# A change to a kernel

A Trainium2 kernel in raw Bass. Each change is traced through the code before it is run; then its result is given, and at the end why.

## The inputs

From the reference program:

~~~python
D_MODEL = 1024
BATCH = 1
SEQ = 256
DEPTH = 1
SSD_HEADS = 16
SSD_HEAD_DIM = 64
SSD_INNER = SSD_HEADS * SSD_HEAD_DIM
SSD_GROUPS = 2
SSD_STATE = 128
SSD_CONV = 4
SSD_CHUNK = 128
CONV_CH = SSD_INNER + 2 * SSD_GROUPS * SSD_STATE
SB_HEADS = 8
SB_HEAD_DIM = 64
SB_INNER = SB_HEADS * SB_HEAD_DIM
SB_BLOCK = 128
N_BRANCH = 2
MEM_LEN = 256
XA_HEADS = 4
XA_HEAD_DIM = 128
XA_INNER = XA_HEADS * XA_HEAD_DIM
N_EXPERTS = 32
TOP_K = 4
D_FF = D_MODEL
SWIGLU_LIMIT = 7.0
SWIGLU_ALPHA = 1.702
MOE_BLOCK = 256
EPS = 1e-6
SPLIT_Z = SSD_INNER
SPLIT_XBC = SPLIT_Z + CONV_CH
SPLIT_DT = SPLIT_XBC + SSD_HEADS
SPLIT_Q = SPLIT_DT + SB_INNER
SPLIT_K = SPLIT_Q + SB_INNER
SPLIT_V = SPLIT_K + SB_INNER
N_IN = SPLIT_V + N_BRANCH * D_MODEL
kernel_name = "hybrid_ssd_stickbreak_moe_block"
~~~

The reference program's inputs, by name, type and shape:

~~~text
x: float32 [1, 256, 1024]
mem: float32 [1, 256, 1024]
g_mix: float32 [1, 1024]
w_in: float32 [1, 1024, 6160]
conv_w: float32 [1, 4, 1536]
conv_b: float32 [1, 1536]
dt_bias: float32 [1, 16]
a_log: float32 [1, 16]
d_skip: float32 [1, 16]
g_ssd: float32 [1, 1024]
w_ssd_out: float32 [1, 1024, 1024]
w_sb_out: float32 [1, 512, 1024]
w_out: float32 [1, 1024, 1024]
g_xattn: float32 [1, 1024]
g_mem: float32 [1, 1024]
w_xq: float32 [1, 1024, 512]
w_xkv: float32 [1, 1024, 1024]
w_xo: float32 [1, 512, 1024]
g_moe: float32 [1, 1024]
w_router: float32 [1, 1024, 32]
b_router: float32 [1, 32]
w_gu: float32 [1, 32, 1024, 2048]
b_gu: float32 [1, 32, 2048]
w_down: float32 [1, 32, 1024, 1024]
b_down: float32 [1, 32, 1024]
g_final: float32 [1024]
~~~

## The kernel

This version passes the check below. Parts that the changes do not touch are left out, as marked.

~~~python
from contextlib import ExitStack
import numpy as np
import concourse.bass as bass
from concourse import mybir
F32 = mybir.dt.float32
F32R = mybir.dt.float32r
BF16 = mybir.dt.bfloat16
U32 = mybir.dt.uint32
I32 = mybir.dt.int32
ALU = mybir.AluOpType
ACT = mybir.ActivationFunctionType
AX = mybir.AxisListType
P = 128
D = 1024
T = 256
TB = T // P
KD = D // P
# ... lines 18 to 24 left out
NE, TOPK, FF = 32, 4, 1024
# ... lines 26 to 35 left out
SLOTS = 64
GE = 4
# ... lines 38 to 41 left out
TABW = (GROUPS + 1) * GE
PAIRS = 10
# ... lines 44 to 63 left out
for _n, _s in enumerate(STRIPES):
    FIRST.setdefault(_s[0], _n)
CHUNKS = [(n, c) for n, st in enumerate(STRIPES) for c in range(st[3] // 4)]
CHUNKS.remove((FIRST["xv"], 1))
CHUNKS.insert(CHUNKS.index((FIRST["xq"], 1)) + 1, (FIRST["xv"], 1))
CHUNK_AT = {c: i for i, c in enumerate(CHUNKS)}
FRONT_CH = len(CHUNKS)
EMPTIED = sorted(range(len(STRIPES)), key=lambda n: CHUNK_AT[(n, STRIPES[n][3] // 4 - 1)])
def emptied(n):
    if STRIPES[n][0] == "xbc":
        return "conv", 4 * (n + 1)
    before = EMPTIED[:EMPTIED.index(n) + 1]
    return STRIPES[n][5], sum(STRIPES[i][5] == STRIPES[n][5] and STRIPES[i][0] != "xbc" for i in before)
# ... lines 77 to 86 left out
def filled(m):
    return 16 * sum(slot(i) == slot(m) for i in range(m + 1))
# ... lines 89 to 117 left out
ONCE = PAIRS
GATHERED_IN = {3: (0, 2, 4, 6), **{n: (2 * (n % GE),) for n in range(GE, NE - GE)}}
GATHERS_BY = {n: GE + sum(len(GATHERED_IN.get(i, ())) for i in range(n + 1)) for n in range(NE)}
TURNED_IN = 6
BIASED_IN = (29, 30)
FIN_IN = (28, 29)
EARLY = [(0, 3), (1, 0), (1, 1), (0, 2), (0, 0), (1, 2), (1, 3)]
# ... lines 125 to 130 stand in the diff
    return HALVED <= quad <= LAST_WHOLE
def pair_sem(m):
    return home(m) - home(m) % 2 if whole(m // 2) else home(m)
# ... lines 134 to 147 stand in the diff
SQUARED = {"x": 1, "y": 5, "mem": 7, "h1": 8, "h2a": 9, "h2b": 10, "final0": 11, "final1": 12}
ROW_MIX, ROW_XATTN, ROW_MEM, ROW_SSD = 0, KD, 2 * KD, 3 * KD
ROW_CW = 4 * KD
ROW_CB = ROW_CW + CONV * NCB
ROW_FIN = ROW_CB + NCB
ROWS = ROW_FIN + KD
NO_LOGIT, TAKEN = -3.0e38, -3.2e38
def build(nc, x, mem, g_mix, w_in, conv_w, conv_b, dt_bias, a_log, d_skip, g_ssd, w_ssd_out,
# ... lines 156 to 160 left out
    with ctx:
        def sb(name, shape, dt=F32):
            return ctx.enter_context(nc.sbuf_tensor(name, shape, dt))
        def sem(name):
            return ctx.enter_context(nc.semaphore(name))
# ... lines 166 to 210 left out
        iota_s = sb("iota_s", [P, SLOTS])
# ... lines 212 to 218 left out
        top8 = sb("top8", [P, TB, 8])
        rsm = sb("rsm", [P, 8])
        xas = sb("xas", [P, 3, 2 * H_XA])
        mask = sb("mask", [P, TB, NE], BF16)
        ones_b = sb("ones_b", [P, P], BF16)
        strict_b = sb("strict_b", [P, P], BF16)
# ... lines 225 to 271 left out
        rankx, gatex = (junk_t[:, i * TB * TABW:(i + 1) * TB * TABW].rearrange("p (b e) -> p b e", b=TB)
# ... lines 273 to 281 left out
        xgT = [xs[:].rearrange("p b d -> p (b d)").rearrange("p (k s) -> p k s", k=KD),
# ... lines 283 to 292 left out
        onehot = scr[:, 0, :].rearrange("p (b e s) -> p b e s", b=TB, e=GE)
        onehot_r = nc.alloc_sbuf_tensor_at("onehot_r", [P, TB, GE, SLOTS], F32R, offset=aligned_of["scr"])
# ... lines 295 to 297 left out
        sel = scr[:, 3, 0:GE * SLOTS].rearrange("p (e s) -> p e s", e=GE)
# ... lines 299 to 310 left out
        def main_pair(m):
            return once[:, :, :] if m == ONCE else pair_home(home(m))
        def main_full(m):
            return once_in if m == ONCE else pair_full[pair_sem(m)]
        def quadrant(i):
            return slice(NE * i, NE * i + NE)
        ps = ctx.enter_context(nc.psum_tensor("ps", [P, 8, 512], F32))
        x_in, prm_in, dtw_in, mem_in, late_in, moe_in = map(
            sem, ("x_in", "prm_in", "dtw_in", "mem_in", "late_in", "moe_in"))
        fin_done, fin_out = sem("fin_done"), sem("fin_out")
        slot_full = [sem(f"slot_full{i}") for i in range(RING_SPLIT)]
        pair_full = [sem(f"pair_full{i}") for i in range(PAIRS)]
        over_full = [sem(f"over_full{i}") for i in range(OLD_PAIRS)]
        chunk_used = sem("chunk_used")
        consts = sem("consts")
        sq_done = sem("sq_done")
        rstd, mean_sq = sem("rstd"), sem("mean_sq")
        hi_ready, xhi_ready, xlo_ready = sem("hi_ready"), sem("xhi_ready"), sem("xlo_ready")
        lo_ready = {"dve": sem("lo_ready_dve"), "pool": sem("lo_ready_pool")}
        normed, normed_act, sq_dve = sem("normed"), sem("normed_act"), sem("sq_dve")
        tr_done = sem("tr_done")
        x_hi, x_hi_dve, x_lo, y_hi, y_lo, m_hi, m_lo, h_hi, h_lo = map(
            sem, ("x_hi", "x_hi_dve", "x_lo", "y_hi", "y_lo", "m_hi", "m_lo", "h_hi", "h_lo"))
        table_in = sem("table_in")
        pt_done, pcol_ready = sem("pt_done"), sem("pcol_ready")
        tap_out, conv_done, silu_done = sem("tap_out"), sem("conv_done"), sem("silu_done")
        stripe_out = {"act": sem("stripe_out_act"), "dve": sem("stripe_out_dve"), "conv": conv_done}
        dt_hi, dt_lo, dt_chan, dt_taken = map(sem, ("dt_hi", "dt_lo", "dt_chan", "dt_taken"))
        dt_proj, dt_raw, dt_log, a_ready, da_ready, d_lo_ready = map(
            sem, ("dt_proj", "dt_raw", "dt_log", "a_ready", "da_ready", "d_lo_ready"))
        cs_done, cs_exp, cb_done, cbm_ready = map(sem, ("cs_done", "cs_exp", "cb_done", "cbm_ready"))
        xs_tr, xs_out, xdt_ready = sem("xs_tr"), sem("xs_out"), sem("xdt_ready")
        d_ready, seg_done, e_ready, g_ready, ydiag = map(
            sem, ("d_ready", "seg_done", "e_ready", "g_ready", "ydiag"))
        y_taken = sem("y_taken")
        xw_ready, st_done, st_out, yoff_done, yoff_taken = map(
            sem, ("xw_ready", "st_done", "st_out", "yoff_done", "yoff_taken"))
        silu_z, gate_sig, y_full = sem("silu_z"), sem("gate_sig"), sem("y_full")
        sb_lg, sb_log, sb_sp, sb_acc, sb_min, sb_w, sb_wm, sb_o, sb_out = map(
            sem, ("sb_lg", "sb_log", "sb_sp", "sb_acc", "sb_min", "sb_w", "sb_wm", "sb_o", "sb_out"))
        xa_lg, xa_max, xa_exp, xa_prob, xa_tr, xa_trout, xa_o, xa_oout, xa_olo = map(
# ... lines 352 to 359 stand in the diff
        ht_done, ht_out, at_done, at_out, yb_ready, comb_done, y_done, yb_last, up_ready, \
            gatehot_made, sel_ready = map(
# ... lines 362 to 371 stand in the diff
            eng.wait_ge(slot_full[slot(m)], filled(m))
            for k in tiles:
                eng.wait_ge(hi_ready, hi_count(m, k))
                c = slice(k * SW, (k + 1) * SW)
                ops.tensor_tensor(w_lo[:, m % SPLIT, c], ring_slot(m)[:, c], w_hi[:, m % SPLIT, c],
                                  ALU.subtract).then_inc(lo_ready[name], 1)
        def overflow_cond(eng):
            eng.wait_ge(rk_ready, 2)
            return eng.value_load(cnt_i[0:1, 0:1], min_val=0, max_val=T) > SLOTS
        @block.sync
        def _(sp_):
            def gate_up_rows(e, quad):
                src = w_gu[0, bass.ds(e, 1), quad * 4 * P:(quad + 1) * 4 * P, :]
                return src.rearrange("e (p k) n -> p (e k) n", p=P)
            def fetch_gate_up(w, e, c, full):
                sp_.dma_start(w, gate_up_rows(e, c // 2)[:, 2 * (c % 2):2 * (c % 2) + 2, :]).then_inc(full, 16)
            def fetch_quad(m, e, c):
                sp_.dma_start(quad_home(m // 2 % QUADS), gate_up_rows(e, c // 2)).then_inc(main_full(m), 16)
# ... lines 390 to 397 left out
            def fetch_down_quad(m, e):
                sp_.dma_start(quad_home(m // 2 % QUADS).rearrange("p a (k n) -> p (a k) n", k=2),
                              w_down[0, bass.ds(e, 1), :, :].rearrange("e (p k) n -> p (e k) n", p=P)
                              ).then_inc(main_full(m), 16)
            def first_free(q):
# ... lines 403 to 406 left out
                elif r == 1 and not late:
# ... lines 408 to 410 left out
                elif r == KV_QUAD and not late:
# ... lines 412 to 414 left out
                elif r == KV_QUAD:
                    sp_.wait_ge(stripe_out["dve"], emptied(FIRST["sb_out"] + 2)[1])
                elif r != SPARE_QUAD:
# ... lines 418 to 426 left out
            for m, (n, c) in enumerate(CHUNKS):
# ... lines 428 to 434 left out
                if m == RING_SPLIT - 1:
                    sp_.dma_start(w_dt[:], w_in[0, :, COL_DT:COL_Q].rearrange("(k p) n -> p k n", p=P)
                                  ).then_inc(dtw_in, 16)
                    for i, vec in enumerate((dt_bias, a_log, d_skip)):
# ... lines 439 to 449 left out
                if m == CHUNK_AT[(FIRST["xk"], 0)]:
                    fetch_down(main_pair(dn_at(0, 0)), 0, 0, main_full(dn_at(0, 0)))
                if m == CHUNK_AT[(FIRST["xk"], 1)]:
                    sp_.wait_ge(sb_o, 4)
                    for i in range(4):
                        sp_.dma_start(bgu[quadrant(i), :], b_gu[0, :, i * SW:(i + 1) * SW]).then_inc(moe_in, 16)
                if m == CHUNK_AT[(FIRST["xv"], 0)]:
                    sp_.wait_ge(chunk_used, products_done(FIRST["sb_out"] + 2))
                    fetch_down(main_pair(dn_at(0, 1)), 0, 1, main_full(dn_at(0, 1)))
                if m == CHUNK_AT[(FIRST["xq"], 0)]:
                    first_free(1)
                    fetch_gate_up(main_pair(1), 0, 1, main_full(1))
            def pair_free(m):
                if m < dn_at(0, 0):
                    first_free(home(m))
                elif m == ONCE:
                    sp_.wait_ge(seeded, TB)
                    sp_.wait_ge(tr_done, 4 * TR_H2 + 4)
# ... lines 468 to 473 stand in the diff
                fetch_gate_up(main_pair(m), n, c, main_full(m))
            for n in range(2, NE + 1):
# ... lines 476 to 482 stand in the diff
                            pair_free(m)
                            fetch_quad(m, n, c)
                if n == NE - 3:
# ... lines 486 to 492 stand in the diff
                        if not whole(m // 2):
                            pair_free(m)
                            fetch_down(main_pair(m), n - 1, c, main_full(m),
                                       tail_full if m == MAIN_PR - 1 else None)
                        elif c == 0:
                            pair_free(m)
# ... lines 499 to 509 left out
            with sp_.If(overflow_cond(sp_)):
                sp_.wait_ge(chunk_used, FRONT_CH + MAIN_PR)
                with sp_.Fori(0, NPASS - 1) as p_:
                    with sp_.Fori(0, NIT) as g:
                        overflow_pairs(p_ * NIT + g, g)
# ... lines 515 to 519 left out
        def _(pool):
            def root(name, c0, cols, width, dve_sums=0):
# ... lines 522 to 525 left out
                nc.gpsimd.tensor_scalar(s, s, 1.0 / width, EPS, ALU.mult, ALU.add).then_inc(mean_sq, 1)
# ... lines 527 to 541 left out
            nc.gpsimd.iota(iota_s[:], pattern=[[1, SLOTS]], base=1, channel_multiplier=0,
# ... lines 543 to 545 left out
            low_part(pool, nc.gpsimd, "pool", 0, tiles=range(LO_HALF, KT))
# ... lines 547 to 549 left out
            nc.gpsimd.tensor_tensor(wr[:], wr[:], gmoe[:].unsqueeze(2).broadcast_to([P, KD, NE]),
                                    ALU.mult).then_inc(wr_ready, 1)
            pool.wait_ge(wr_ready, 1)
            for i in range(4):
# ... lines 554 to 556 left out
                nc.gpsimd.tensor_copy(identx[quadrant(i), 0:NPASS * NE].rearrange("p (a e) -> p a e", e=NE),
                                      one.unsqueeze(1).broadcast_to([NE, NPASS, NE])).then_inc(consts, 1)
# ... lines 559 to 561 left out
            nc.gpsimd.tensor_copy(ones_b[:], ones[:]).then_inc(consts, 1)
            nc.gpsimd.tensor_copy(strict_b[:], u_strict[:]).then_inc(consts, 1)
# ... lines 564 to 585 left out
        def _(pe):
# ... lines 587 to 609 left out
            def channel_products(n, src, c, b0, tiles):
# ... lines 611 to 614 left out
                for cb in range(4):
                    if n == FIRST["xq"] and c == 1 and cb == 2:
                        i.then_inc(xq_half, 1)
                    for k in range(4):
                        if cb == 0:
                            if tiles is not None:
                                pe.wait_ge(tiles, 4 * c + k + 1)
# ... lines 622 to 628 left out
            def first_products(c, b0, passes):
                m = CHUNK_AT[(0, c)]
                for q in (0, 2, 1):
                    w, a = passes[q]
                    for k in range(4):
# ... lines 634 to 641 left out
                        for cb in range(4):
                            i = mm(ps[:, b0 + cb // 2, (cb % 2) * T:(cb % 2 + 1) * T],
                                   w[:, k, cb * P:(cb + 1) * P], a[:, t, :],
                                   start=(t == 0 and q == 0 and cb % 2 == 0), stop=(t == KD - 1 and q == 1),
                                   skip_group_check=True)
# ... lines 647 to 661 left out
            def token_products(n, src, c, b0, tiles, blocks=range(TB), middle=None):
                passes = pairs(CHUNK_AT[(n, c)], src)
                for b in blocks:
# ... lines 665 to 667 left out
                    for k in range(4):
                        if middle is not None and k == 3:
                            middle()
                        if b == 0:
                            if tiles is not None:
                                pe.wait_ge(tiles, 4 * c + k + 1)
# ... lines 674 to 698 left out
            def ones_products(times, bank=2):
                for _ in range(times):
                    mm(ps[:, bank, 0:P], ones[:], ones[:], start=True, stop=True)
# ... lines 702 to 707 left out
            pe.wait_ge(normed_act, 1)
# ... lines 709 to 802 left out
            def sb_logits(i):
# ... lines 804 to 810 left out
                for e in range(2):
                    r = slice(64 * e, 64 * e + 64)
                    mm(ps[:, b0 + e, 0:T], kT[r, i, 0:P], qT[r, i, :], start=True, stop=False,
                       skip_group_check=True)
                    j = mm(ps[:, b0 + e, T:SBC], kT[r, i, P:T], qT[r, i, P:T], start=False, stop=False,
                           skip_group_check=True)
                j.then_inc(sb_lg, 1)
            def sb_stay(i):
                b0 = 4 + 2 * (i % 2)
                for e in range(2):
# ... lines 821 to 823 left out
                    mm(ps[:, b0 + e, T:SBC], nl_incl, s[:, T:SBC], start=False, stop=False,
                       skip_group_check=True)
                    j = mm(ps[:, b0 + e, P:T], nones, s[:, T:SBC], start=False, stop=True,
                           skip_group_check=True)
                j.then_inc(sb_acc, 1)
            def sb_values(i):
                b0 = 4 + 2 * (i % 2)
                for e in range(2):
# ... lines 832 to 834 left out
                    mm(o[:, 0:T], v[:, 0, hd * DH:(hd + 1) * DH], wsb[i % 2][:, e, 0:T], start=True, stop=False,
                       skip_group_check=True)
# ... lines 837 to 877 left out
            stripe(FIRST["xk"], memT2, parts=(1,), tiles=m_lo)
# ... lines 879 to 886 left out
            stripe(FIRST["xq"], xT, tiles=h_lo)
            for hd in range(H_XA):
                if hd == 0:
                    pe.wait_ge(xq_out, 1)
                elif hd == 2:
# ... lines 892 to 917 left out
            def h_transposes(half, b, bank):
                for k in range(4):
                    i = nc.tensor.transpose(ps[:, bank, k * P:(k + 1) * P], pair_rows(h)[:, b, half, k, :], ident[:])
# ... lines 921 to 937 left out
            pe.wait_ge(h2_added, 2)
            pe.wait_ge(h2_dve, 1)
            h_transposes(1, 1, H2_BANKS[1])
            pe.wait_ge(h2_dve, 2)
            router(1, 0).then_inc(rt_done, 1)
# ... lines 943 to 962 stand in the diff
                    for b in range(TB):
                        hot = onehot_r[:, b, :, :].rearrange("p e s -> p (e s)")
# ... lines 965 to 980 stand in the diff
                pe.wait_ge(gather_out, k0 // 2 - 1)
                bank = 7 - k0 // 2 % 2
                for k in range(2):
                    c = slice((k0 - 4 + k) * P, (k0 - 3 + k) * P)
                    for b in range(TB):
                        mm(ps[:, bank, k * T:(k + 1) * T], back_hi[:, b, c], first_hot[:, b, :],
                           start=(b == 0), stop=False)
                        i = mm(ps[:, bank, k * T:(k + 1) * T], back_lo[:, b, c], first_hot[:, b, :],
# ... lines 989 to 995 stand in the diff
                    for half in range(2):
                        t = mm(ps[quadrant(half), 6, b * P:(b + 1) * P], gate_d[:, b, :], ident[:],
                               start=True, stop=True)
                t.then_inc(rk_done, 1)
            def combine(done=comb_done, each=False, hot=hotT):
                for b in range(TB):
                    if b and each:
                        i.then_inc(done, 1)
                    for half in range(2):
                        r = slice(64 * half, 64 * half + 64)
                        i = mm(ps[:, 2 * b + half, :], hot[r, b, :], yb[r, :], start=False, stop=False,
                               skip_group_check=True)
                i.then_inc(done, 1)
            def down_bias(b):
                for half in range(2):
                    mm(ps[:, 2 * b + half, :], gateT[quadrant(half), b, :], bdn[quadrant(half), :],
                       start=False, stop=False, skip_group_check=True)
            def final_gain(half):
                for c in range(4):
                    g = pcol[:, ROW_FIN + 4 * half + c:ROW_FIN + 4 * half + c + 1].broadcast_to([P, P])
                    i = mm(ps[:, 7, c * P:(c + 1) * P], g, ident[:], start=True, stop=True)
                i.then_inc(fin_done, 1)
            def gate_up(j, homes, with_gathers=False, between=None):
                xg = xgT[j // GE]
                for k in range(KD):
                    if with_gathers and k % 2 == 0:
# ... lines 1022 to 1025 left out
                    w = gu[:, k % 2, :]
                    for q in range(2):
                        for half in range(2):
                            i = mm(ps[64 * half:64 * half + 64, 4 + q, :],
                                   xg[:, k, (j % GE) * SLOTS:(j % GE + 1) * SLOTS],
                                   w[:, q * FF + half * 512:q * FF + half * 512 + 512],
# ... lines 1032 to 1037 stand in the diff
                    if between is not None and k == 3:
                        between()
            def down(homes, tail=False, between=None, turned=actT):
                for k in range(FF // P):
                    if between is not None and k == 4:
                        between()
# ... lines 1044 to 1047 left out
                    if tail and k == FF // P - 2:
                        pe.wait_ge(tail_full, 16)
                    for half in range(2):
                        i = mm(ps[64 * half:64 * half + 64, 6, :], turned[:, k, :],
                               w[:, k % 4, half * 512:(half + 1) * 512],
                               start=(k == 0), stop=(k == FF // P - 1), skip_group_check=True)
                    if k % 4 == 3:
                        i.then_inc(chunk_used, 1)
            def main_home(m):
                return main_full(m), pair_filled(m), main_pair(m)
            def turn_hot(j, bank=6):
                for b in range(TB):
                    i = nc.tensor.transpose(ps[:, bank, b * P:(b + 1) * P],
# ... lines 1061 to 1067 left out
                               start=True, stop=True)
                i.then_inc(at_done, 1)
            def turn_first():
                pe.wait_ge(act_ready, 1)
                turn_act()
                turn_hot(0)
# ... lines 1074 to 1080 stand in the diff
                        between=turn_first if n == 1 else None)
                if n == 0:
                    pe.wait_ge(gu_read, 1)
                    bias(1)
                    continue
                pe.wait_ge(at_out, n)
                ks = GATHERED_IN.get(n, ())
                if n == GE - 1 or ks and n % GE == 0:
                    pe.wait_ge(hot_ready, n // GE + 2)
# ... lines 1090 to 1101 left out
                    turn_hot(NE - 1, 4)
                down(lambda c, n=n: main_home(dn_at(n - 1, c)),
                     between=turn_last if n == NE - 1 else second_gather if len(ks) > 1 else None)
                if len(ks) > 2:
                    pe.wait_ge(gather_out, GATHERS_BY[n - 1] + 2)
                    gather(ks[2])
# ... lines 1108 to 1114 stand in the diff
                        pe.wait_ge(sel_ready, n // GE + 2)
                    pe.wait_ge(gu_read, n + 1)
                    bias((n + 1) % GE)
                if n == 1:
                    pe.wait_ge(seeded, TB)
                pe.wait_ge(yb_ready, n + 1)
# ... lines 1121 to 1134 left out
                if n == TURNED_IN:
                    pe.wait_ge(gt_out, 1)
                    pe.wait_ge(rk_ready, 1)
# ... lines 1138 to 1141 left out
            def overflow_experts(it):
# ... lines 1143 to 1145 left out
                for j in range(BODY):
# ... lines 1147 to 1150 left out
                    if j % GE == 0:
                        pe.wait_ge(hot_ready, it * 2 + (NIT * 2 + j // GE + 2))
# ... lines 1153 to 1162 left out
                    bias((j + 1) % GE)
# ... lines 1164 to 1166 left out
            with pe.If(overflow_cond(pe)):
                pe.wait_ge(hot_kept, 1)
                pe.wait_ge(hot_ready, NE // GE + 1)
# ... lines 1170 to 1175 left out
                bias(0)
                with pe.Fori(0, NPASS - 1) as p_:
                    with pe.Fori(0, NIT) as g:
                        overflow_experts(p_ * NIT + g)
# ... lines 1180 to 1184 left out
                pe.wait_ge(hot_kept, 2)
# ... lines 1186 to 1188 left out
        def _(act):
            af = nc.scalar.activation
            count = [0]
            def step(ins):
                count[0] += 1
                ins.then_inc(act_step, 1)
                act.wait_ge(act_step, count[0])
# ... lines 1196 to 1209 left out
            def normalise(dst, src, c0, rstds):
                act.wait_ge(rstd, rstds)
                af(dst[:, 0], src[:, 0], ACT.Copy, scale=ss[:, c0:c0 + 1]).then_inc(normed_act, 1)
# ... lines 1213 to 1229 left out
            af(rsm[:, 0:4], mhalf[:], ACT.Square).then_inc(table_in, 1)
# ... lines 1231 to 1270 left out
            af(dt4[:, 3], dt4[:, 2], ACT.Ln, bias=1.0).then_inc(dt_log, 1)
# ... lines 1272 to 1325 left out
            def sb_softplus(pair):
# ... lines 1327 to 1340 left out
                for i in pair:
                    af(sp[i % 2], sp[i % 2], ACT.Ln, bias=1.0).then_inc(sb_log, 1)
# ... lines 1343 to 1397 left out
            for hd in range(H_XA):
                act.wait_ge(xa_max, hd + 1)
                for b in range(TB):
                    u = 2 * hd + b
                    af(prob[:, u, :], ps[:, 4 + hd, b * T:(b + 1) * T], ACT.Exp, bias=xas[:, 0, u:u + 1],
# ... lines 1403 to 1411 left out
            def h2_copy(half, b, bank, nth):
                act.wait_ge(tr_done, 4 * TR_H2 + nth)
                af(nT[:, 4 * half:4 * half + 4, b * P:(b + 1) * P], ps[:, bank, :].rearrange("p (k t) -> p k t", k=4),
                   ACT.Copy).then_inc(h2_act, 1)
            def norm_block(b):
                act.wait_ge(rstd, 5 + b)
                af(paired(hn2)[:, b], pair_rows(h)[:, b], ACT.Copy, scale=ss[:, 10 + b:11 + b]).then_inc(normed_act, 1)
# ... lines 1419 to 1425 left out
            h2_copy(1, 1, H2_BANKS[1], 4)
            norm_block(1)
            for b in range(TB):
                af(ps[:, 2 * b:2 * b + 2, :].rearrange("p a d -> p (a d)"), h[:, b], ACT.Copy).then_inc(seeded, 1)
            act.wait_ge(normed_act, 3)
# ... lines 1431 to 1439 stand in the diff
                af(sg, gl, ACT.Sigmoid, scale=ALPHA).then_inc(sg_ready, 1)
            def take_hot(n, dst=hotT, bank=6):
                act.wait_ge(ht_done, n + 1)
                af(dst.rearrange("p b t -> p (b t)"), ps[:, bank, 0:2 * P], ACT.Copy).then_inc(ht_out, 1)
            def take_act(n, dst=actT):
# ... lines 1445 to 1450 left out
            for n in range(NE):
                gate(n)
                if n in FIN_IN:
                    take_gain(n - FIN_IN[0])
                if n == 2:
                    act.wait_ge(chunk_used, FRONT_CH + ONCE + 1)
# ... lines 1457 to 1463 stand in the diff
                    take_hot(n)
                else:
                    take_act(n, actT_last)
                    take_hot(n, hotT_last, 4)
            with act.If(overflow_cond(act)):
                act.wait_ge(comb_done, NE - 1)
                act.wait_ge(ht_out, NE)
                af(hotT, hotT_last, ACT.Copy).then_inc(hot_kept, 1)
                with act.Fori(1, NPASS) as p_:
                    with act.Fori(0, NIT) as g:
                        for j in range(BODY):
                            n = (p_ * NIT + g) * BODY + j
# ... lines 1476 to 1480 left out
                af(hotT_last, hotT, ACT.Copy).then_inc(hot_kept, 1)
# ... lines 1482 to 1487 left out
        def _(dve):
            V = nc.vector
            count = [0]
            def step(ins):
                count[0] += 1
                ins.then_inc(dve_step, 1)
                dve.wait_ge(dve_step, count[0])
            def squares(dst, src, c0):
                V.tensor_tensor_reduce(out=dst[:, 1, :], in0=src[:, 1, :], in1=src[:, 1, :], scale=1.0, scalar=0.0,
                                       op0=ALU.mult, op1=ALU.add,
                                       accum_out=ss[:, c0 + 1:c0 + 2]).then_inc(sq_dve, 1)
            def normalise(dst, src, c0, blocks=(1,)):
                for b in blocks:
                    V.tensor_scalar(dst[:, b], src[:, b], ss[:, c0 + b:c0 + b + 1], None,
                                    ALU.mult).then_inc(normed, 1)
# ... lines 1503 to 1510 left out
            def low_tiles(lo, hi, gain, quarters, high, ready, first=0):
                for j in quarters:
                    dve.wait_ge(high, 2 * (j - first) + 2)
                    for k in (2 * j, 2 * j + 1):
                        V.scalar_tensor_tensor(out=lo[:, k, :], in0=ps[:, K_BANK[j], k % 2 * T:(k % 2 + 1) * T],
                                               scalar=gain[:, k:k + 1], in1=hi[:, k, :], op0=ALU.mult,
                                               op1=ALU.subtract).then_inc(ready, 1)
            dve.wait_ge(tr_done, 1)
            for k in range(2):
                V.tensor_scalar(xT_hi[:, k, :], ps[:, K_BANK[0], k * T:(k + 1) * T], g_mix_k[:, k:k + 1], None,
                                ALU.mult).then_inc(x_hi_dve, 1)
            low_tiles(xT_lo, xT_hi, g_mix_k, (0,), x_hi_dve, x_lo)
            low_part(dve, V, "dve", 0, tiles=range(LO_HALF))
# ... lines 1524 to 1549 left out
            V.tensor_tensor(dt4[:, 0], ps[:, 4, 0:32].rearrange("p (b h) -> p b h", b=TB), per_head(0),
                            ALU.add).then_inc(dt_raw, 1)
            dve.wait_ge(dt_raw, 1)
            V.scalar_tensor_tensor(out=dt4[:, 1], in0=dt4[:, 0], scalar=-1.0, in1=dt4[:, 0],
                                   op0=ALU.mult, op1=ALU.max).then_inc(dt_raw, 1)
# ... lines 1555 to 1558 left out
            V.scalar_tensor_tensor(out=dt4[:, 5], in0=dt4[:, 4], scalar=-1.0, in1=per_head(1),
                                   op0=ALU.mult, op1=ALU.mult).then_inc(da_ready, 1)
# ... lines 1561 to 1565 left out
            def d_factor(j):
# ... lines 1567 to 1569 left out
                V.tensor_tensor(dfac_hi[:, j % 2, :].rearrange("p (h l) -> p h l", h=4),
                                u_incl.unsqueeze(1).broadcast_to([P, 4, P]),
                                dt4[:, 5, b, 4 * q:4 * q + 4].unsqueeze(2).broadcast_to([P, 4, P]),
                                ALU.mult).then_inc(d_ready, 1)
            def g_factor(j):
# ... lines 1575 to 1578 left out
                V.tensor_tensor(gfac[:, j % 2, :].rearrange("p (h l) -> p h l", h=4),
                                efac[:, j % 2, :].rearrange("p (h l) -> p h l", h=4),
                                cbm[:, b * GRP + q // 2, :].unsqueeze(1).broadcast_to([P, 4, P]),
                                ALU.mult).then_inc(g_ready, 1)
# ... lines 1583 to 1586 left out
            V.tensor_tensor(cbm[:], ps[:, 5, :].rearrange("p (c l) -> p c l", c=4),
                            u_incl.unsqueeze(1).broadcast_to([P, 4, P]), ALU.mult).then_inc(cbm_ready, 1)
# ... lines 1589 to 1602 left out
            def take_y(b, half):
                dve.wait_ge(ydiag, 4 * b + 2 * half + 2)
                yy = xs[:, b, half * 512:(half + 1) * 512]
                V.tensor_tensor(yy, ps[:, 4 + half, :], yy, ALU.add).then_inc(y_taken, 1)
# ... lines 1607 to 1623 left out
            V.tensor_tensor(xw.rearrange("p (h d) -> p h d", d=PD), xdt[:, 0, :].rearrange("p (h d) -> p h d", d=PD),
                            heads(dt4[:, 7, 0, :]), ALU.mult).then_inc(xw_ready, 1)
# ... lines 1626 to 1632 left out
            V.tensor_tensor(yo, ps[:, 6:8, :].rearrange("p a (h d) -> p (a h) d", d=PD), heads(dt4[:, 6, 1, :]),
                            ALU.mult).then_inc(yoff_taken, 1)
# ... lines 1635 to 1640 left out
            def sb_softplus(i):
# ... lines 1642 to 1645 left out
                V.tensor_tensor(a, a, keep, ALU.mult).then_inc(sb_sp, 1)
                V.tensor_tensor(b, b, keep, ALU.mult).then_inc(sb_sp, 1)
# ... lines 1648 to 1653 left out
            def sb_mask(i):
                dve.wait_ge(sb_w, i + 1)
                a, b = diag(wsb[i % 2])
                V.tensor_tensor(a, a, keep, ALU.mult).then_inc(sb_wm, 1)
                V.tensor_tensor(b, b, keep, ALU.mult).then_inc(sb_wm, 1)
# ... lines 1659 to 1668 left out
            V.tensor_tensor(xs[:], xs[:], z, ALU.mult).then_inc(y_full, 1)
# ... lines 1670 to 1676 left out
            for b in range(TB):
                step(V.tensor_scalar(xs[:, b, 0:512], xs[:, b, 0:512], ss[:, 4 + 2 * b:5 + 2 * b], None, ALU.mult))
                V.tensor_scalar(xs[:, b, 512:], xs[:, b, 512:], ss[:, 5 + 2 * b:6 + 2 * b], None,
                                ALU.mult).then_inc(normed, 1)
# ... lines 1681 to 1694 left out
            for n in range(2):
# ... lines 1696 to 1698 left out
                V.tensor_tensor(merged[:, :, c], ps[:, 2 * (s % 2):2 * (s % 2) + 2, :], gates[:, :, c],
                                ALU.mult).then_inc(stripe_out["dve"], 1)
# ... lines 1701 to 1705 left out
                V.tensor_tensor(merged[:, :, c], stick, merged[:, :, c], ALU.add).then_inc(stripe_out["dve"], 1)
# ... lines 1707 to 1714 left out
            def add_stripe(name, n):
# ... lines 1716 to 1718 left out
                V.tensor_tensor(hc, ps[:, 2 * (s % 2):2 * (s % 2) + 2, :], hc,
                                ALU.add).then_inc(stripe_out["dve"], 1)
# ... lines 1721 to 1728 left out
            for hd in range(H_XA):
                dve.wait_ge(xa_lg, hd + 1)
                u = slice(2 * hd, 2 * hd + 2)
                step(V.tensor_reduce(xas[:, 0, u], ps[:, 4 + hd, :].rearrange("p (b m) -> p b m", b=TB),
                                     AX.X, ALU.max, negate=True))
                V.tensor_tensor(xas[:, 0, u], xas[:, 0, u], ss[:, 8:8 + TB], ALU.mult).then_inc(xa_max, 1)
            for hd in range(H_XA):
                dve.wait_ge(xa_exp, 2 * hd + 2)
                u = slice(2 * hd, 2 * hd + 2)
                step(V.reciprocal(xas[:, 2, u], xas[:, 1, u]))
                V.tensor_tensor(prob[:, u, :], prob[:, u, :], xas[:, 2, u].unsqueeze(2).broadcast_to([P, TB, T]),
                                ALU.mult).then_inc(xa_prob, 1)
# ... lines 1741 to 1750 left out
            def add_block(b):
                hc = h[:, b, SW:2 * SW]
                V.tensor_tensor(hc, ps[:, 2 * (n % 2) + b, :], hc, ALU.add).then_inc(h2_added, 1)
            def h2_copy(half, b, bank, nth):
                dve.wait_ge(tr_done, 4 * TR_H2 + nth)
                V.tensor_copy(nT[:, 4 * half:4 * half + 4, b * P:(b + 1) * P],
                              ps[:, bank, :].rearrange("p (k t) -> p k t", k=4)).then_inc(h2_dve, 1)
            def next_sel(col):
                V.tensor_copy(sel, identx[:, bass.ds(col, GE)].unsqueeze(2)
                              .broadcast_to([P, GE, SLOTS])).then_inc(sel_ready, 1)
# ... lines 1761 to 1769 left out
            for b in range(TB):
                dve.wait_ge(rstd, 5 + b)
                dve.wait_ge(rt_done, b + 1)
                step(V.scalar_tensor_tensor(out=lg[:, b, 0:NE], in0=ps[:, 6 + b, 0:NE],
                                            scalar=ss[:, 10 + b:11 + b], in1=brt[:], op0=ALU.mult, op1=ALU.add))
                step(V.max(out=top8[:, b, :], in_=lg[:, b, 0:NE]))
                step(V.memset(top8[:, b, TOPK:], NO_LOGIT))
# ... lines 1777 to 1788 stand in the diff
                    i = V.tensor_tensor(dst[:, b], iota_b,
                                        rankx[:, b, bass.ds(col, GE)].unsqueeze(2).broadcast_to([P, GE, SLOTS]),
                                        ALU.is_equal)
                    if b == TB - 1:
                        i.then_inc(ins_sem, 1)
            def take_gathered(buf, k0, bank=7):
# ... lines 1795 to 1801 stand in the diff
            first_taken(0)
            first_taken(2)
            dve.wait_ge(rt_exp, 2)
            chosen = lg_left[:, :, 0:NE]
            step(V.tensor_tensor(chosen, chosen, mask[:], ALU.mult))
            step(V.tensor_reduce(rsm[:, 2:2 + TB], chosen, AX.X, ALU.add))
# ... lines 1808 to 1820 stand in the diff
            first_taken(6)
            def selections(gr, n, hot=onehot_r):
                dve.wait_ge(hot_ready, gr + 1)
                for b in range(TB):
                    i = V.tensor_tensor(gatehot[:, b],
                                        hot[:, b].unsqueeze(2).broadcast_to([P, GE, 2, SLOTS]),
                                        gatex[:, b, bass.ds(gr * GE, GE)].unsqueeze(2).unsqueeze(2)
                                        .broadcast_to([P, GE, 2, SLOTS]), ALU.mult)
                i.then_inc(gatehot_made, 1)
                dve.wait_ge(gathered, n + GE)
                dve.wait_ge(gatehot_made, gr + 1)
                next_onehot(gr * GE + GE, hot_ready)
            def activations(n, used):
# ... lines 1834 to 1838 left out
                V.scalar_tensor_tensor(out=ul, in0=ul, scalar=1.0, in1=gl, op0=ALU.add,
                                       op1=ALU.mult).then_inc(up_ready, 1)
                dve.wait_ge(up_ready, n + 1)
                dve.wait_ge(sg_ready, n + 1)
                V.tensor_tensor(actv.rearrange("s (k q) -> s k q", k=8), ul.rearrange("s (q k) -> s k q", k=8),
                                sg.rearrange("s (q k) -> s k q", k=8), ALU.mult).then_inc(act_ready, 1)
# ... lines 1845 to 1849 left out
            for n in range(NE):
                if n % GE == 0:
                    if n > 0:
                        dve.wait_ge(ht_done, n)
                    selections(n // GE, n, onehot if n == 0 else onehot_r)
                activations(n, FRONT_CH + gu_at(n, GU_PR))
                for i, k0 in enumerate(GATHERED_IN.get(n, ())[:3]):
                    dve.wait_ge(gathered, GATHERS_BY[n - 1] + i + 1)
                    take_gathered(xgT[1 - n // GE % 2], k0)
# ... lines 1859 to 1862 left out
                for k0 in GATHERED_IN.get(n, ())[3:]:
                    dve.wait_ge(gathered, GATHERS_BY[n])
                    take_gathered(xgT[1 - n // GE % 2], k0)
                if n == TURNED_IN:
                    dve.wait_ge(gt_out, 1)
                    V.tensor_reduce(cnt_f[:], ps[:, 6, T:T + NE], AX.X, ALU.max).then_inc(rk_ready, 1)
                    dve.wait_ge(rk_ready, 1)
                    V.tensor_copy(cnt_i[:], cnt_f[:]).then_inc(rk_ready, 1)
            def overflow_experts(it):
                for j in range(BODY):
# ... lines 1873 to 1877 left out
                    dve.wait_ge(gathered, n + GE + 1)
                    take_gathered(xgT[1 - j // GE], 2 * (j % GE))
                    if j % GE == GE - 1:
                        next_sel((it * 2 + (NIT * 2 + j // GE + 1)) * GE)
            with dve.If(overflow_cond(dve)):
                dve.wait_ge(fin_out, 2)
                dve.wait_ge(hot_kept, 1)
                for j in range(GE):
                    dve.wait_ge(gathered, NE + j + 1)
                    take_gathered(xgT[0], 2 * j)
# ... lines 1888 to 1894 left out
            whole = [ps[:, 2 * b:2 * b + 2, :].rearrange("p a d -> p (a d)") for b in range(TB)]
            dve.wait_ge(fin_out, 2)
            for b in range(TB):
                dve.wait_ge(rstd, 7 + b)
                V.scalar_tensor_tensor(out=xn[:, b, :], in0=whole[b], scalar=ss[:, 12 + b:13 + b], in1=gfin,
                                       op0=ALU.mult, op1=ALU.mult).then_inc(out_ready, 1)
# ... lines 1901 to 1916 left out
~~~

## The check

Each version is built for the chip and then run in the instruction-level simulator with its race detector on. The run must end, and the outputs must be finite and agree with the reference within bounds. A version can fail by a data race, a semaphore race, a deadlock, NaN or inf, wrong values, a read of memory that it has not written, or a refusal by the build. The simulator fills memory that was never written with NaN and refuses most reads of bytes that still belong to an earlier tile.

## Change 1, to the kernel above

~~~diff
--- before.py
+++ after.py
@@ -125,6 +125,8 @@
 HALVED = 5 * QUADS
 SHIFTED = 2 * HALVED
 LAST_WHOLE = MAIN_PR // 2 - 11
+TORN = (ONCE + 1, ONCE + 2)
+H2_NORMED = 2
 def home(m):
     return (m - (ONCE < m < SHIFTED)) % PAIRS
 def whole(quad):
@@ -134,14 +136,14 @@
 def pair_filled(m):
     if m == ONCE:
         return 16
-    return 16 * sum(i != ONCE and pair_sem(i) == pair_sem(m) and not (whole(i // 2) and i % 2)
-                    for i in range(m + 1 if not whole(m // 2) else m - m % 2 + 1))
+    return 16 * sum((i != ONCE and pair_sem(i) == pair_sem(m) and not (whole(i // 2) and i % 2)) + (
+        i in TORN and pair_sem(i) == pair_sem(m)) for i in range(m + 1 if not whole(m // 2) else m - m % 2 + 1))
 def last_user(m):
     return max(i for i in range(m - m % 2 if whole(m // 2) else m)
                if i != ONCE and (home(i) == home(m) or whole(m // 2) and home(i) // 2 == home(m) // 2))
 TR_X, TR_Y, TR_MEM, TR_MERGED, TR_H1, TR_H2 = range(6)
 NORMED = [1, 3, 5]
-WARM = (18, 8, 4)
+WARM = (18, 8)
 XLO = {TR_MERGED: (2, 4)}
 K_BANK = (5, 7, 4, 6)
 H2_BANKS = (4, 5)
@@ -352,8 +354,8 @@
             sem, ("xa_lg", "xa_max", "xa_exp", "xa_prob", "xa_tr", "xa_trout", "xa_o", "xa_oout", "xa_olo"))
         xq_half, xq_out, xa_trout_dve, xo_half, h2_added, h2_act, h2_dve, wr_ready = map(
             sem, ("xq_half", "xq_out", "xa_trout_dve", "xo_half", "h2_added", "h2_act", "h2_dve", "wr_ready"))
-        rt_done, rt_max, rt_exp, rt_mask, rk_done, rk_ready, gt_out = map(
-            sem, ("rt_done", "rt_max", "rt_exp", "rt_mask", "rk_done", "rk_ready", "gt_out"))
+        rt_done, rt_exp, rt_mask, rk_done, rk_ready, gt_out = map(
+            sem, ("rt_done", "rt_exp", "rt_mask", "rk_done", "rk_ready", "gt_out"))
         hot_ready, gathered, gather_out = sem("hot_ready"), sem("gathered"), sem("gather_out")
         gl_ready, gu_read, sg_ready, act_ready = map(
             sem, ("gl_ready", "gu_read", "sg_ready", "act_ready"))
@@ -362,10 +364,10 @@
             sem, ("ht_done", "ht_out", "at_done", "at_out", "yb_ready", "comb_done", "y_done",
                   "yb_last", "up_ready", "gatehot_made",
                   "sel_ready"))
-        hot_kept = sem("hot_kept")
+        hot_kept, tile_used, hot_half = sem("hot_kept"), sem("tile_used"), sem("hot_half")
         dve_step, act_step = sem("dve_step"), sem("act_step")
         out_sem, out_ready = sem("out_sem"), sem("out_ready")
-        tail_full, seeded, bdn_in, once_in = sem("tail_full"), sem("seeded"), sem("bdn_in"), sem("once_in")
+        tail_full, seeded, once_in = sem("tail_full"), sem("seeded"), sem("once_in")
         rounded, hn_lo_ready = sem("rounded"), sem("hn_lo_ready")
         block = ctx.enter_context(nc.Block())
         def low_part(eng, ops, name, m, tiles=range(KT)):
@@ -468,6 +470,12 @@
                     sp_.wait_ge(rt_done, TB)
                 else:
                     sp_.wait_ge(chunk_used, FRONT_CH + last_user(m) + 1)
+            def fetch_torn(m, e, c):
+                rows = gate_up_rows(e, c // 2)[:, 2 * (c % 2):2 * (c % 2) + 2, :]
+                sp_.wait_ge(tile_used, TORN.index(m) + 1)
+                sp_.dma_start(main_pair(m)[:, 0, :], rows[:, 0, :]).then_inc(main_full(m), 16)
+                pair_free(m)
+                sp_.dma_start(main_pair(m)[:, 1, :], rows[:, 1, :]).then_inc(main_full(m), 16)
             for n, c in EARLY:
                 m = gu_at(n, c)
                 pair_free(m)
@@ -476,7 +484,9 @@
                 for c in range(GU_PR):
                     if n < NE:
                         m = gu_at(n, c)
-                        if not whole(m // 2):
+                        if m in TORN:
+                            fetch_torn(m, n, c)
+                        elif not whole(m // 2):
                             pair_free(m)
                             fetch_gate_up(main_pair(m), n, c, main_full(m))
                         elif c % 2 == 0:
@@ -486,7 +496,7 @@
                     sp_.wait_ge(chunk_used, FRONT_CH + gu_at(NE - GE - 1, GU_PR))
                     for half in range(2):
                         sp_.dma_start(bdn[quadrant(half), :], b_down[0, :, half * SW:(half + 1) * SW]
-                                      ).then_inc(bdn_in, 16)
+                                      ).then_inc(moe_in, 16)
                 for c in range(DN_PR):
                     if n >= 2:
                         m = dn_at(n - 1, c)
@@ -943,20 +953,20 @@
             router(0, 1)
             pe.wait_ge(h2_act, 2)
             router(1, 1).then_inc(rt_done, 1)
-            def bias(e):
-                for i in range(4):
+            def bias(e, halves=range(4)):
+                for i in halves:
                     q, half = i // 2, i % 2
                     mm(ps[64 * half:64 * half + 64, 4 + q, :], sel[quadrant(i), e, :], bgu[quadrant(i), :],
                        start=True, stop=False, skip_group_check=True)
-            ones_products(WARM[2], 4)
             pe.wait_ge(consts, N_CONST + 2)
-            pe.wait_ge(rt_mask, 2)
-            mm(ps[:, 7, 0:NE], strict_b[:], mask[:, 0, :], start=True, stop=True)
-            mm(ps[:, 7, NE:2 * NE], ones_b[:], mask[:, 0, :], start=True, stop=False)
-            mm(ps[:, 7, NE:2 * NE], strict_b[:], mask[:, 1, :], start=False, stop=True).then_inc(rk_done, 1)
+            pe.wait_ge(rt_mask, 1)
+            mm(ps[:, 6, NE:2 * NE], strict_b[:], mask[:, 0, :], start=True, stop=True).then_inc(rk_done, 1)
             pe.wait_ge(moe_in, 64)
             pe.wait_ge(sel_ready, 1)
-            bias(0)
+            bias(0, (0, 1))
+            pe.wait_ge(rt_mask, 2)
+            mm(ps[:, 6, 2 * NE:3 * NE], ones_b[:], mask[:, 0, :], start=True, stop=False)
+            mm(ps[:, 6, 2 * NE:3 * NE], strict_b[:], mask[:, 1, :], start=False, stop=True).then_inc(rk_done, 1)
             def gather(k0):
                 for k in range(2):
                     c = slice((k0 + k) * P, (k0 + k + 1) * P)
@@ -965,16 +975,21 @@
                         mm(ps[:, 7, k * T:(k + 1) * T], hn_hi[:, b, c], hot, start=(b == 0), stop=False)
                         i = mm(ps[:, 7, k * T:(k + 1) * T], hn_lo[:, b, c], hot, start=False, stop=(b == 1))
                 i.then_inc(gathered, 1)
-            def first_gather(k0):
-                if k0 == 0:
-                    pe.wait_ge(hot_ready, 1)
-                    pe.wait_ge(normed_act, 3)
+            def first_gather(k0, tiles=range(2)):
                 bank = 7 - k0 // 2 % 2
-                for k in range(2):
-                    for b in range(TB):
+                for b in range(TB):
+                    if k0 == 0 and b == 0:
+                        pe.wait_ge(hot_half, 1)
+                        pe.wait_ge(normed_act, H2_NORMED)
+                    elif k0 == 0:
+                        pe.wait_ge(hot_ready, 1)
+                        pe.wait_ge(normed_act, H2_NORMED + 1)
+                    for k in tiles:
                         i = mm(ps[:, bank, k * T:(k + 1) * T], hn2[:, b, (k0 + k) * P:(k0 + k + 1) * P],
-                               onehot[:, b, :, :].rearrange("p e s -> p (e s)"), start=(b == 0), stop=(b == 1))
-                i.then_inc(gathered, 1)
+                               onehot[:, b, :, :].rearrange("p e s -> p (e s)"),
+                               start=(b == 0 and k == tiles[0]), stop=(b == 1), skip_group_check=True)
+                if 1 in tiles:
+                    i.then_inc(gathered, 1)
             def back_gather(k0):
                 pe.wait_ge(rounded, 2)
                 pe.wait_ge(hn_lo_ready, 1)
@@ -989,7 +1004,7 @@
                                start=False, stop=(b == 1))
                 i.then_inc(gathered, 1)
             def turn_gates():
-                pe.wait_ge(rt_mask, 3)
+                pe.wait_ge(rt_mask, 4)
                 mm(ps[:, 6, T:T + NE], ones_b[:], mask[:, 0, :], start=True, stop=False)
                 mm(ps[:, 6, T:T + NE], ones_b[:], mask[:, 1, :], start=False, stop=True).then_inc(rk_done, 1)
                 for b in range(TB):
@@ -1032,6 +1047,10 @@
                                    start=False, stop=(k == KD - 1), skip_group_check=True)
                     if k % 2:
                         i.then_inc(chunk_used, 1)
+                    elif with_gathers and k // 2 < len(TORN):
+                        i.then_inc(tile_used, 1)
+                    if with_gathers and k == 0:
+                        first_gather(2)
                     if with_gathers and k == 3:
                         back_gather(4)
                         back_gather(6)
@@ -1074,7 +1093,7 @@
             for n in range(NE):
                 if n == 0:
                     first_gather(0)
-                    first_gather(2)
+                    bias(0, (2, 3))
                 elif n % GE == 0:
                     pe.wait_ge(gather_out, n + GE)
                 gate_up(n % BODY, lambda c, n=n: main_home(gu_at(n, c)), with_gathers=n == 0,
@@ -1108,7 +1127,7 @@
                 if n in FIN_IN:
                     final_gain(n - FIN_IN[0])
                 if n in BIASED_IN:
-                    pe.wait_ge(bdn_in, 32)
+                    pe.wait_ge(moe_in, 64 + 32)
                     down_bias(n - BIASED_IN[0])
                 if n < NE - 1:
                     if n % GE == GE - 1:
@@ -1431,9 +1450,8 @@
             af(back_hi[:], hn2[:, :, SW:], ACT.Copy).then_inc(rounded, 1)
             act.wait_ge(hot_ready, 1)
             af(first_hot[:], onehot.rearrange("p b e s -> p b (e s)"), ACT.Copy).then_inc(rounded, 1)
-            act.wait_ge(rt_max, 1)
+            act.wait_ge(rt_mask, 3)
             for b in range(TB):
-                act.wait_ge(rt_mask, b + 1)
                 af(lg_left[:, b, 0:NE], lg[:, b, 0:NE], ACT.Exp, bias=rsm[:, b:b + 1]).then_inc(rt_exp, 1)
             def gate(n):
                 act.wait_ge(gl_ready, n + 1)
@@ -1457,7 +1475,7 @@
                     act.wait_ge(gathered, GE)
                     af(hn_hi[:], hn2[:], ACT.Copy).then_inc(rounded, 1)
                 if n == TURNED_IN:
-                    act.wait_ge(rk_done, 3)
+                    act.wait_ge(rk_done, 4)
                     af(gateT[:].rearrange("p b t -> p (b t)"), ps[0:2 * NE, 6, 0:T], ACT.Copy).then_inc(gt_out, 1)
                 if n < NE - 1:
                     take_act(n)
@@ -1777,12 +1795,7 @@
                 step(V.match_replace(out=lg_left[:, b, :], in_to_replace=top8[:, b, :], in_values=lg[:, b, :],
                                      imm_value=TAKEN))
                 V.tensor_scalar(mask[:, b], lg_left[:, b, 0:NE], TAKEN, None, ALU.is_equal).then_inc(rt_mask, 1)
-            V.tensor_scalar(rsm[:, 0:TB], top8[:, :, 0], -1.0, None, ALU.mult).then_inc(rt_max, 1)
             dve.wait_ge(rt_mask, 2)
-            dve.wait_ge(rk_done, 1)
-            r0 = rankx[:, :, 0:NE]
-            step(V.scalar_tensor_tensor(out=r0, in0=ps[:, 7, 0:TB * NE].rearrange("p (b e) -> p b e", b=TB),
-                                        scalar=1.0, in1=mask[:], op0=ALU.add, op1=ALU.mult))
             iota_b = iota_s[:].unsqueeze(1).broadcast_to([P, GE, SLOTS])
             def next_onehot(col, ins_sem, dst=onehot_r):
                 for b in range(TB):
@@ -1795,7 +1808,13 @@
                 g = gmoe[:, k0:k0 + 2].unsqueeze(2).broadcast_to([P, 2, T])
                 V.tensor_tensor(buf[:, k0:k0 + 2, :], ps[:, bank, :].rearrange("p (k s) -> p k s", k=2), g,
                                 ALU.mult).then_inc(gather_out, 1)
-            next_onehot(0, hot_ready, onehot)
+            for b, half in enumerate((hot_half, hot_ready)):
+                dve.wait_ge(rk_done, b + 1)
+                step(V.scalar_tensor_tensor(out=rankx[:, b, 0:NE], in0=ps[:, 6, (1 + b) * NE:(2 + b) * NE],
+                                            scalar=1.0, in1=mask[:, b], op0=ALU.add, op1=ALU.mult))
+                V.tensor_tensor(onehot[:, b], iota_b, rankx[:, b, 0:GE].unsqueeze(2).broadcast_to([P, GE, SLOTS]),
+                                ALU.is_equal).then_inc(half, 1)
+            V.tensor_scalar(rsm[:, 0:TB], top8[:, :, 0], -1.0, None, ALU.mult).then_inc(rt_mask, 1)
             def first_taken(k0):
                 dve.wait_ge(gathered, k0 // 2 + 1)
                 take_gathered(xgT[0], k0, 7 - k0 // 2 % 2)
@@ -1808,13 +1827,13 @@
             step(V.reciprocal(rsm[:, 4:4 + TB], rsm[:, 2:2 + TB]))
             V.tensor_tensor(gate_d[:], chosen, rsm[:, 4:4 + TB].unsqueeze(2).broadcast_to([P, TB, NE]),
                             ALU.mult).then_inc(rt_mask, 1)
-            dve.wait_ge(rt_mask, 3)
+            dve.wait_ge(rt_mask, 4)
             step(V.memset(rankx[:, :, NPASS * NE:], -1.0))
             step(V.memset(gatex[:, :, NPASS * NE:], 0.0))
             for p_ in range(NPASS):
                 c = slice(p_ * NE, (p_ + 1) * NE)
                 if p_:
-                    step(V.tensor_scalar(rankx[:, :, c], r0, -float(SLOTS * p_), None, ALU.add))
+                    step(V.tensor_scalar(rankx[:, :, c], rankx[:, :, 0:NE], -float(SLOTS * p_), None, ALU.add))
                 step(V.tensor_copy(gatex[:, :, c], gate_d[:]))
             V.memset(yb, 0.0).then_inc(yb_ready, 1)
             first_taken(4)
~~~

### Trace

1. Hunks in order.
 - Constants: `TORN = (11, 12)`, `H2_NORMED = 2`. `pair_filled` counts a torn fetch twice. `WARM` loses its third entry.
 - Semaphores: `rt_max` and `bdn_in` go; `tile_used` and `hot_half` arrive.
 - SP: `fetch_torn` splits fetches 11 and 12 into two DMAs. The `bdn` load counts on `moe_in`.
 - PE: `bias` takes halves. The rank products move from bank 7 to bank 6, columns NE:3NE, as two increments of `rk_done`. `bias(0)` splits around them.
 - PE: `first_gather` waits per block. `first_gather(2)` moves inside `gate_up` after k = 0, and `tile_used` is incremented at k = 0 and k = 2.
 - `turn_gates` waits `rt_mask` 4, and the `down_bias` wait becomes `moe_in` 96.
 - ACT: Exp waits `rt_mask` 3; the gate copy waits `rk_done` 4.
 - DVE: ranks and one-hots are made per block, the negated max counts on `rt_mask`, and `r0` is replaced by `rankx[:, :, 0:NE]`.

2. Torn fetches. Is the target row free? `home(11) = (11-1)%10 = 0` and `home(12) = 1`. For m = 11 the first DMA waits `tile_used` 1, which expert 0's k = 0 products increment. Those products read `gu[:, 0, :]`, the very row that is replaced. Row 1 follows `pair_free(11)`, a wait for `chunk_used >= FRONT_CH + last_user(11) + 1` with last user 0. For m = 12, `tile_used` 2 comes from k = 2, which reads row 0 of pair 1. Matmuls complete in program order according to the Trainium skill's TensorE page, so both increments cover the earlier readers.

3. Counts on `pair_full`. Pair 0 is filled to 16 by m = 0. For m = 11 the sum is 1 + 2 = 3, hence 48, and two further DMAs of 16 bring exactly 48. Could the two share the semaphore wrongly? The wait asks for the full total of both. The wait at 16 for m = 0 stands before k = 0's products, so it has passed before either DMA is issued. Pair 1 behaves the same way, and later fetches include the doubled entry. The exact body of `gu_at` is left out; ring positions 11 and 12 as gate-up pairs 1 and 2 of expert 2 fit `ONCE = 10` and the GE/pair arithmetic.

4. Does SP's new wait form a cycle? Expert 0's k = 0 and k = 2 need pairs 0 and 1, which are fetched earlier (`(0,0)` in EARLY, pair 1 at the xq chunk). `tile_used` therefore does not depend on any fetch after SP's wait. No cycle shows.

5. The bias weights. `bdn` is issued after `chunk_used` reaches `FRONT_CH + gu_at(NE-GE-1, GU_PR)`. PE passed `pe.wait_ge(moe_in, 64)` long before that, so 64 cannot be met by these DMAs. 96 is the total of six DMAs.

6. `rt_mask` now runs: mask 0 gives 1, mask 1 gives 2, negated max gives 3, `gate_d` gives 4. ACT's Exp at 3 is after `rsm` and both masks. DVE waits `rt_exp` 2 before `chosen`. `turn_gates` and DVE wait 4. `rk_done` goes 1, 2 for ranks, 3 for counts, 4 for the transposed gates, so ACT's wait of 4 corresponds to the old 3.

7. The rank products against DVE, by bank. Logits sit in `ps[:, 6 + b, 0:NE]`. PE waits `rt_mask` 1, after DVE has finished reading bank 6 for block 0, then writes bank 6 columns 32:64 and increments `rk_done` to 1. At that time DVE is reading bank 7 for block 1, a different bank. Then `bias(0, (0, 1))` writes bank 4.

8. Next, PE has `pe.wait_ge(rt_mask, 2)` followed by `mm(ps[:, 6, 2 * NE:3 * NE], ones_b[:], mask[:, 0, :], ...)` and a second product into the same columns 64:96 of bank 6. DVE has `dve.wait_ge(rt_mask, 2)`, then in its loop at b = 0 `dve.wait_ge(rk_done, 1)`, then a `scalar_tensor_tensor` with `in0=ps[:, 6, NE:2 * NE]`. What orders that read with those two writes? `rk_done` 1 was raised before `rt_mask` 2 was even awaited by PE, so DVE does not wait for block 1's products. PE in turn waits for nothing that follows DVE's read; `hot_half` is awaited only later, in `first_gather(0)`. Both engines are released by the same increment.

9. Do disjoint columns save it? The bytes are disjoint: 32:64 against 64:96. Both accesses cover all 128 partitions of bank 6. The Trainium skill's PSUM page says that a TensorE write and a VectorE read in one bank × quadrant at the same time raise `PSUM_COLLISION`, disjoint columns included, and that ordering must be by bank. The former code put both blocks under one `rk_done` before any DVE read. The kernel elsewhere separates the engines by bank: in TURNED_IN, DVE waits `gt_out` 1 before reading columns T:T+NE of bank 6, although ACT reads columns 0:T.

10. Could timing part them? PE has only two bias products between `rt_mask` 1 and 2, while DVE has several stepped operations for block 1. PE is likely idle at the wait, and both start together. In any case no semaphore orders them.

11. Remaining places. `start=True` on columns 64:96 clears bank 6's written bits but not its data, so block 0's ranks survive. In `first_gather(0)`, `start` appears only at b = 0, k = 0; k = 1 finds its bits cleared and overwrites, then b = 1 adds. Its bank 7 was last read by DVE before `rt_mask` 2. `first_gather(2)` fills bank 6 after `hot_ready` 1, hence after both rank reads, and `gather_out` for k = 2 comes from `first_taken(2)` without a cycle.

12. `hot_half` releases `onehot[:, 0]` while DVE writes `onehot[:, 1]`; the bytes differ. `normed_act` is 2 after `norm_block(0)` and 3 after `norm_block(1)`, consistent with ACT's own wait of 3. `bias(0, (2, 3))` writes bank 5 before `gate_up` accumulates there; the h2 copies from banks 4 and 5 were awaited.

13. Weighing: the pair fetches, counters and flags close. The one open place is bank 6, with PE writing block 1's rank products while DVE reads block 0's ranks, both released by `rt_mask` 2. Nothing orders them on any schedule, and no earlier fault precedes it. The forecast is a race report of the PSUM bank kind; a pass would need the detector to look at bytes only.

Verdict before the run: it fails with a data race (chance of passing: 10 in 100).

### Result

The version failed with a data race.

~~~text
PsumBankConflict: PSUM bank conflict (core 0): DVE READ(ps) and the earlier PE WRITE(ps) both use PSUM bank 6, partitions 0-31, and nothing orders them: the earlier instruction is PE instruction #1678 and engine DVE is only synchronized with PE instructions through #1674.
Prior Instruction I-3371 :  PE Matmult out=[dt.float32@ps_set+3136:[[4096, 128], [1, 32]]] in=[dt.bfloat16@mask_set+32:[[64, 128], [1, 32]], dt.bfloat16@strict_b_set:[[128, 128], [1, 128]]] start_tensor_calc=False stop_tensor_calc=True tile_size=(128, 128) tile_position=(0, 0)  update:S[rk_done]++1
Current Instruction I-8464 : DVE TensorScalarPtr wait:S[rk_done]>=1 out=[dt.float32@junk_set:[[528, 128], [1, 32]]] in=[dt.float32@ps_set+3104:[[4096, 128], [1, 32]], 1, dt.bfloat16@mask_set:[[64, 128], [1, 32]]] op0=AluOpType.add reverse0=False op1=AluOpType.mult reverse1=False apply_transpose=False is_tensor_scalar_addr=False is_scalar_tensor_tensor=True is_tensor_tensor_scan=False negate_second_output=False  update:S[dve_step]++1
~~~

## Trying a fix

Step 8 found this: PE #1678 writes block 1's ranks at ps+3136, DVE reads block 0's at ps+3104, both bank 6, and `rk_done` 1 covers only #1674. Block 1 needs another bank: `first_gather(0)` refills 7 after `hot_half`, while 5 stays free until `bias(0, (2, 3))`.

~~~diff
--- before.py
+++ after.py
@@ -966,6 +966,6 @@
             bias(0, (0, 1))
             pe.wait_ge(rt_mask, 2)
-            mm(ps[:, 6, 2 * NE:3 * NE], ones_b[:], mask[:, 0, :], start=True, stop=False)
-            mm(ps[:, 6, 2 * NE:3 * NE], strict_b[:], mask[:, 1, :], start=False, stop=True).then_inc(rk_done, 1)
+            mm(ps[:, 5, 2 * NE:3 * NE], ones_b[:], mask[:, 0, :], start=True, stop=False)
+            mm(ps[:, 5, 2 * NE:3 * NE], strict_b[:], mask[:, 1, :], start=False, stop=True).then_inc(rk_done, 1)
             def gather(k0):
                 for k in range(2):
@@ -1811,5 +1811,5 @@
             for b, half in enumerate((hot_half, hot_ready)):
                 dve.wait_ge(rk_done, b + 1)
-                step(V.scalar_tensor_tensor(out=rankx[:, b, 0:NE], in0=ps[:, 6, (1 + b) * NE:(2 + b) * NE],
+                step(V.scalar_tensor_tensor(out=rankx[:, b, 0:NE], in0=ps[:, 6 - b, (1 + b) * NE:(2 + b) * NE],
                                             scalar=1.0, in1=mask[:, b], op0=ALU.add, op1=ALU.mult))
                 V.tensor_tensor(onehot[:, b], iota_b, rankx[:, b, 0:GE].unsqueeze(2).broadcast_to([P, GE, SLOTS]),
~~~

Block 0's read in bank 6 now runs beside writes to bank 5 only. DVE reads bank 5 after `rk_done` 2, and `bias(0, (2, 3))` rewrites it after `first_gather(0)` has awaited `hot_ready` 1, which follows that read. The earlier h2 copies out of bank 5 were awaited through `h2_act` and `h2_dve`. What remains is a second fault hidden behind the first, in the torn fetches or a left-out wait; no printed line shows one. Chance of passing: 86 in 100.

The patched version passed the check.

The run confirms that with block 1's ranks in bank 5 no unordered access remains that the check reports; the patched version was not run on a chip. The patch cures the fault without an added wait: block 0's read may still overlap block 1's products, now in another bank. The try's words "beside writes to bank 5 only" leave out `bias(0, (0, 1))`: its products follow the increment to `rk_done` 1 and nothing orders them with that read either, but they write bank 4, so they do no harm. It gives up no part of the change, and the printed code shows no other place to mend. The pass does not prove the torn fetches or the split bias alone.

## Why change 1 failed

The deciding rule, from the Trainium skill's PSUM page, is that engines are kept apart by bank × quadrant, not by address. In the kernel before the change, both blocks' products stood under one `rk_done`, so DVE read neither until both were written. A chip is exposed too (not run): by that page an overlap raises `PSUM_COLLISION`, and colliding reads mostly return wrong data.

The trace in hindsight. Steps 8 and 9 decided it, and the run of the patched version bears them out. Step 10 miscounts: between its waits for `rt_mask` 1 and 2, PE has block 0's rank product as well as the two bias products, and waits for `moe_in` and `sel_ready`; the verdict does not rest on this. Recounted: `pair_filled(11)` is 16·(1 + 2) = 48, `home(11)` is 0, `home(12)` is 1, `rk_done` runs to 4 and `moe_in` to 96.

Step 3's placing of pairs 11 and 12 rests on the left-out `gu_at`, and it also leans on constants not printed. Step 10's likely overlap is an estimate; the message shows only missing order. The patched version keeps the torn fetches, `tile_used`, the split bias and the merged semaphores, so the check accepts them together. The trace named no second fault, and none showed.

To carry over. When one PSUM result is split into parts that are signalled separately, check for each part's read that no later part's matmul writes the same bank and quadrant unordered. If the parts move to different banks, recheck which bank the next matmuls enter on the early signal.
